# A change to a kernel

A Trainium2 kernel in raw Bass. Each change is traced through the code before it is run; then its result is given, and at the end why.

## The inputs

From the reference program:

~~~python
D_MODEL = 1024
BATCH = 1
SEQ = 512
DEPTH = 2
GRID_W = 64
CTX_LEN = 256
HEAD_DIM = 64
MIX_WIDTH = D_MODEL
GROUP_WIDTH = MIX_WIDTH // 2
N_Q_HEADS = GROUP_WIDTH // HEAD_DIM
N_KV_HEADS = N_Q_HEADS // 4
KV_WIDTH = N_KV_HEADS * HEAD_DIM
HYENA_WIDTH = GROUP_WIDTH
HYENA_ORDER = 2
HYENA_SHORT_CONV = 3
HYENA_EMB = 33
HYENA_HIDDEN = 64
HYENA_DECAY_TARGET = 1e-2
HYENA_SHORT_DECAY_PCT = 0.3
HYENA_LONG_DECAY_PCT = 1.5
Q_BLOCK = 128
WINDOW = 128
NA_ROWS = 8
NA_COLS = 16
ROPE_THETA = 10000.0
EPS = 1e-6
NEG_INF = -1e30
N_EVEN = (DEPTH + 1) // 2
N_ODD = DEPTH // 2
EVEN_SPLITS = (GROUP_WIDTH, KV_WIDTH, KV_WIDTH, (HYENA_ORDER + 1) * HYENA_WIDTH, GROUP_WIDTH, HYENA_WIDTH)
ODD_SPLITS = (GROUP_WIDTH, KV_WIDTH, KV_WIDTH, GROUP_WIDTH, GROUP_WIDTH, GROUP_WIDTH, GROUP_WIDTH, GROUP_WIDTH)
IN_WIDTH = sum(EVEN_SPLITS)
DH = 64
QBLK = 128
NSA_HEADS = 8
NSA_GROUPS = 2
NSA_R = NSA_HEADS // NSA_GROUPS
L_CMP = 32
D_CMP = 16
CMP_HIDDEN = 128
L_SLC = 64
N_SEL = 8
def setup_inputs(seed=0):
    out = dict(first_inputs(seed))
    for name, value in second_inputs(seed + 1).items():
        if name != "x":
            out[name + "_2"] = value
    return out
def setup_inputs(seed=0):
    import zlib
    import numpy as np
    out = dict(_drawn_inputs(seed))
    spreads = {}
    factors = {'glob_q_norm': 8.0,
     'glob_k_norm': 8.0,
     'win_q_norm': 8.0,
     'win_k_norm': 8.0,
     'win_sink': 8.0,
     'nat_q_norm': 8.0,
     'nat_k_norm': 8.0,
     'nat_rpb': 8.0,
     'cmp_pe_2': 8.0,
     'mla_q_norm_2': 8.0,
     'mla_kv_norm_2': 8.0}
    for name, (base, spread) in spreads.items():
        noise = np.random.default_rng([zlib.crc32(name.encode()), seed]).standard_normal(out[name].shape)
        drawn = base * np.exp(spread * noise) if base else spread * noise
        out[name] = jnp.asarray(drawn.astype(out[name].dtype))
    for name, factor in factors.items():
        out[name] = (out[name] * factor).astype(out[name].dtype)
    return out
~~~

## The kernel

This version passes the check below. Parts that the changes do not touch are left out, as marked.

~~~python
import math
import numpy as np
import concourse.bass as bass
from concourse import mybir
from concourse.alu_op_type import AluOpType as ALU
F32 = mybir.dt.float32
F32R = mybir.dt.float32r
ACT = mybir.ActivationFunctionType
AX = mybir.AxisListType
FAR = 1e30
HIGH = 3e38
EPS = 1e-6
# ... lines 13 to 15 left out
XR = 3328
RAW = XR + 6144
HL = RAW + 4096
BIG = HL + 8192
# ... lines 20 to 27 left out
    def next(self):
        self.n += 1
        return self.sem, self.n
    def last(self):
        return self.sem, self.n
# ... lines 33 to 37 left out
        self.sem, self.n, self.results, self.at = nc.alloc_semaphore(name), 0, results, None
    def step(self):
        self.n += 1
        self.at = (self.sem, self.n)
        return self.sem, 1
    def event(self):
        up = self.results.up()
        self.at = (self.results.sem, self.results.sent)
        return up
# ... lines 47 to 54 left out
def bcast(ap, at, n):
    dims = [list(d) for d in ap.ap]
    dims.insert(at, [0, n])
    return bass.AP(ap.tensor, ap.offset, dims)
def rows(w, r0, kt, c0, c1):
    return w[r0:r0 + 128 * kt, c0:c1].rearrange("(k p) n -> p k n", p=128)
def program(nc, D, out):
# ... lines 62 to 65 left out
    PS = nc.alloc_psum_tensor("PS", [128, 8, 512], F32)
    mm = Signal(nc, "psum_ready")
    dv, ac, gp = Signal(nc, "dve_result"), Signal(nc, "act_result"), Signal(nc, "pool_result")
    vl, al, gl = Lane(nc, "dve_order", dv), Lane(nc, "act_order", ac), Lane(nc, "pool_order", gp)
# ... lines 70 to 72 left out
    def sb(off, *dims):
        lo, hi, place = [p for p in places if p[0] <= off][-1]
        assert off + math.prod(dims) <= hi
        x = place[:, off - lo:off - lo + math.prod(dims)]
        if len(dims) == 2:
            x = x.rearrange("p (a b) -> p a b", a=dims[0])
        if len(dims) == 3:
            x = x.rearrange("p (a b c) -> p a b c", a=dims[0], b=dims[1])
        return x
# ... lines 82 to 84 left out
    def grid(base, n, *dims):
        s = math.prod(dims)
        return [sb(base + i * s, *dims) for i in range(n)]
# ... lines 88 to 96 left out
        after = [mm.last(), vl.at, al.at, gl.at]
# ... lines 98 to 118 left out
        i, at = len(chunks), list(at)
# ... lines 120 to 128 left out
        before = chunks[i - 2]["count"] if i > 1 else 0
# ... lines 130 to 144 left out
    def wide(w, c0, split, place=None):
        chunk([rows(w, 0, 8, c0, c0 + 256)], (8, 256), split, place)
    def wide_pairs(w, c0, place=None):
# ... lines 148 to 155 left out
    for i, c0 in enumerate([0, 256, 512, 2304, 2560, 768, 1024, 1280, 1536, 1792, 2048, 2816, 3072]):
        if c0 in PAIRS:
# ... lines 158 to 164 left out
    for c0 in range(0, 3328, 256):
        if c0 in PAIRS:
# ... lines 167 to 180 left out
        for c0, c1 in [(1304, 1560), (1560, 1816)]:
# ... lines 182 to 184 left out
        for c0, c1 in [(1848, 2104), (2104, 2360), (2360, 2616)]:
# ... lines 186 to 211 left out
    def act_split(i):
        x = chunks[i]
        a.wait_ge(*x["loaded"])
# ... lines 215 to 276 left out
    small = cst(512)
# ... lines 278 to 281 left out
    aff = [cst(8, 2, 2) for l in range(2)]
# ... lines 283 to 293 left out
    X = sb(XR, 6, 1024)
# ... lines 295 to 300 left out
    def start():
# ... lines 302 to 308 left out
        def pool():
# ... lines 310 to 317 left out
            g.memset(sc_, 0.0).then_inc(*gl.step())
        def act():
            a.wait_ge(*ld_c.all())
            a.activation(ctmp, cT, ACT.Tanh, scale=0.5).then_inc(*al.event())
            a.wait_ge(*half)
            a.activation(c4[:, :, 0:2], ctmp, ACT.Copy).then_inc(*al.event())
        def dve():
# ... lines 325 to 334 left out
            v.tensor_tensor(c4[:, :, 2:4], ctmp, c4[:, :, 0:2].bitcast(F32), ALU.subtract).then_inc(*vl.event())
# ... lines 336 to 343 left out
    def act_sqrt(t1, x, ready):
        a.wait_ge(*ready)
        a.activation(t1, x, ACT.Sqrt).then_inc(*al.event())
    def dve_rsqrt(r, x, t1, rooted):
        v.wait_ge(*rooted)
# ... lines 349 to 357 left out
    def load_x(after):
        for tok in after:
            g.wait_ge(*tok)
# ... lines 361 to 372 stand in the diff
                    *(al.event() if t == 5 else al.step()))
            act_sqrt(small[:, 16:22], small[:, 0:6], mean)
        def dve():
            v.wait_ge(*squared)
            v.tensor_scalar(small[:, 0:6], small[:, 0:6], 1.0 / 1024, EPS, ALU.mult, ALU.add).then_inc(*vl.event())
            dve_rsqrt(small[:, 8:14], small[:, 0:6], small[:, 16:22], rooted).then_inc(*vl.step())
            v.wait_ge(*vl.at)
            v.wait_ge(*loaded)
            for t in range(6):
                m = v.tensor_scalar(xn[:, t, :], X[:, t, :], small[:, 8 + t:9 + t], None, ALU.mult)
            m.then_inc(*vl.event())
        act()
        dve()
        return done
    unfolded = []
    def ada_step(l, n):
        w, tw, i = take(False)
        b = bank()
        free, full = psum_free[b], mm.next()
# ... lines 392 to 405 left out
    def ada_fold():
        while unfolded:
# ... lines 408 to 419 left out
            v.tensor_tensor(ada[l][:, 2 * n:2 * n + 2, :], PS[:, b, 0:4].rearrange("p (a b) -> p a b", a=2),
                            bcast(bada[l][:, 2 * n:2 * n + 2], 2, 2), ALU.add).then_inc(*vl.event())
    def modulation(l):
        done = dv.next()
        v.wait_ge(*vl.at)
        v.tensor_scalar(aff[l][:, :, :, 0], ada[l][:, 8:16, :], 1.0, None, ALU.add).then_inc(*vl.step())
        v.wait_ge(*vl.at)
        v.tensor_tensor(aff[l][:, :, :, 0], aff[l][:, :, :, 0], bcast(ng[l], 2, 2), ALU.mult).then_inc(*vl.step())
        v.wait_ge(*vl.at)
        v.tensor_copy(aff[l][:, :, :, 1], ada[l][:, 0:8, :]).then_inc(*vl.event())
        return done
    def gates(l, dst):
        work = []
# ... lines 433 to 458 left out
    def modulated(l, hT, xn, tmp, ready, t_mod):
        work = []
# ... lines 461 to 465 left out
        def tensor():
            for tok in ready:
                pe.wait_ge(*tok)
            for k, c, ts, b, free, full, value, low in work:
                pe.wait_ge(*free)
                for n, t in enumerate(ts):
                    m = pe.transpose(PS[:, b, n * 128:n * 128 + 128], xn[:, t, k * 128:k * 128 + 128], ident[:, :])
                m.then_inc(*mm.up())
        def act():
            a.wait_ge(*t_mod)
            for i, (k, c, ts, b, free, full, value, low) in enumerate(work):
                n = len(ts) * 128
# ... lines 478 to 484 stand in the diff
                             scale=aff[l][:, k, c, 0:1]).then_inc(*al.event())
        def dve():
            v.wait_ge(*t_mod)
            for k in range(8):
                for i in (2 * k, 2 * k + 1):
# ... lines 490 to 495 stand in the diff
                    v.tensor_tensor(hT[1][:, k, c * 512:c * 512 + n], tmp[i % len(tmp)][:, 0:n],
                                    hT[0][:, k, c * 512:c * 512 + n].bitcast(F32), ALU.subtract).then_inc(*vl.event())
        tensor()
        act()
        dve()
    def project3(x, tiles, n, parts, between=None):
        w, tw, i = take()
        half = len(tiles) // 2 if between else len(tiles)
        pe.wait_ge(*tw)
        project3_tiles(w, x, tiles[:half], n, parts)
        if between:
            between()
            project3_tiles(w, x, tiles[half:], n, parts)
        used(i, mm.last())
    def project3_tiles(w, x, tiles, n, parts):
        work = []
# ... lines 512 to 536 left out
    def project_from(w, tw, kt, c0, n, hT, tiles, dst_of, first=(), scale=None):
        work = []
# ... lines 539 to 550 left out
        def dve():
            for t, b, free, on_v, full, _ in work:
                if on_v:
# ... lines 554 to 556 left out
                    else:
                        v.tensor_scalar(dst_of(t), PS[:, b, 0:n], scale, None, ALU.mult).then_inc(*vl.event())
# ... lines 559 to 569 left out
        work = []
# ... lines 571 to 590 left out
    def project_silu(spans, hT, dst_of, tmp, between=None):
        w, tw, i = take()
# ... lines 593 to 598 left out
    def silu_strip(w, j, spans, hT, dst, tmp):
        work = []
# ... lines 601 to 609 left out
        def act():
            a.wait_ge(*vl.at)
            for i, (t0, n, b, free, full, tanh, out_) in enumerate(work):
# ... lines 613 to 615 left out
                a.activation(tmp[:, 0:n], PS[:, b, 0:n], ACT.Tanh, scale=0.5).then_inc(*al.event())
# ... lines 617 to 624 left out
    def head_norm(Q, tiles, nh, gain, t_gain, tmp, q_heads, after):
        ss, rr, t1 = small[:, 0:6 * nh], small[:, 128:128 + 6 * nh], small[:, 256:256 + 6 * nh]
        i, j = tiles[0] * nh, (tiles[-1] + 1) * nh
        mean, rooted = dv.next(), ac.next()
        def act():
            act_sqrt(t1[:, i:j], ss[:, i:j], mean)
        def dve():
            for tok in after:
                v.wait_ge(*tok)
            for t in tiles:
                v.wait_ge(*vl.at)
                v.tensor_tensor(tmp[:, 0:nh * 64], Q(t), Q(t), ALU.mult).then_inc(*vl.step())
                v.wait_ge(*vl.at)
                v.tensor_reduce(ss[:, t * nh:t * nh + nh], tmp[:, 0:nh * 64].rearrange("p (h d) -> p h d", d=64), AX.X,
                                ALU.add).then_inc(*vl.step())
            v.wait_ge(*vl.at)
            v.tensor_scalar(ss[:, i:j], ss[:, i:j], 1.0 / 64, EPS, ALU.mult, ALU.add).then_inc(*vl.event())
            dve_rsqrt(rr[:, i:j], ss[:, i:j], t1[:, i:j], rooted).then_inc(*vl.step())
            if q_heads:
                r3 = rr[:, i:j].rearrange("p (t h) -> p t h", h=nh)[:, :, 0:q_heads]
                v.wait_ge(*vl.at)
                v.tensor_scalar(r3, r3, -0.125, None, ALU.mult).then_inc(*vl.step())
            v.wait_ge(*t_gain)
            for t in tiles:
                q = Q(t).rearrange("p (h d) -> p h d", d=64)
                v.wait_ge(*vl.at)
                v.tensor_tensor(q, q, bcast(rr[:, t * nh:t * nh + nh], 2, 64), ALU.mult).then_inc(*vl.step())
                v.wait_ge(*vl.at)
                v.tensor_tensor(Q(t), Q(t), gain, ALU.mult).then_inc(*vl.step())
        act()
        dve()
    def dve_rope(Q, tiles, nh, tmp):
        for t in tiles:
            q = Q(t).rearrange("p (h d two) -> p h d two", d=32, two=2)
            x0, x1 = q[:, :, :, 0], q[:, :, :, 1]
            c, s = bcast(cos1[:, t, :], 1, nh), bcast(sin1[:, t, :], 1, nh)
            u = [tmp[:, i * nh * 32:(i + 1) * nh * 32].rearrange("p (h d) -> p h d", d=32) for i in range(4)]
            v.wait_ge(*vl.at)
            v.tensor_tensor(u[0], x0, c, ALU.mult)
            v.tensor_tensor(u[1], x1, s, ALU.mult)
            v.tensor_tensor(u[2], x0, s, ALU.mult)
            v.tensor_tensor(u[3], x1, c, ALU.mult).then_inc(*vl.step())
# ... lines 667 to 673 stand in the diff
            for t in range(nt):
                b = bank()
                work.append((n, t, w, tw, b, psum_free[b], mm.next(), dv.next(), gp.next()))
                psum_free[b] = work[-1][7]
                used(i, work[-1][6])
                if turned and n == 3 and t:
                    turns[t - 1] = plan_turn(t - 1)
        if turned:
            turns[nt - 1] = plan_turn(nt - 1)
        def turn(t, added):
            pe.wait_ge(*added)
            tensor_turn(turns[t])
        def tensor():
            for tok in ready:
                pe.wait_ge(*tok)
            for i, (n, t, w, tw, b, free, full, gated, added) in enumerate(work):
# ... lines 690 to 696 left out
            if turned:
                turn(nt - 1, work[-1][8])
        def dve():
            for tok in ready:
                v.wait_ge(*tok)
            for i, (n, t, w, tw, b, free, full, gated, added) in enumerate(work):
                if turned and n == 3 and t == 2:
# ... lines 704 to 707 left out
                v.tensor_tensor(tmp[i % 2], PS[:, b, 0:256], GB[0 if t < 4 else 1][:, n * 256:n * 256 + 256], ALU.mult
                                ).then_inc(*vl.event())
                if n == 3 and t - 1 in turns:
                    dve_turn_low(turns[t - 1])
            if turned:
                dve_turn_low(turns[nt - 1])
# ... lines 714 to 719 stand in the diff
                g.wait_ge(*gated)
                g.tensor_tensor(x, x, tmp[i % 2], ALU.add).then_inc(*gl.event())
        tensor()
# ... lines 723 to 725 left out
    def transposed(blocks):
        work = []
# ... lines 728 to 731 left out
        def tensor():
            for srcs, dsts, b, free, on_v, full, _ in work:
                pe.wait_ge(*free)
                for i, x in enumerate(srcs):
                    m = pe.transpose(PS[0:x.shape[1], b, i * 128:i * 128 + 128], x, ident[:, :])
# ... lines 737 to 755 left out
    def paired_attention(jobs, P, PT, banks=1, ready=(), extra=None):
        steps, end = [], 0
        for n, j in enumerate(jobs):
            nq, nk = j["nq"], len(j["keys"])
# ... lines 760 to 795 left out
        sc, tr, pv, mx, ex, rr, nv, nb, pt = {}, {}, {}, {}, {}, {}, {}, {}, {}
        final, last_turn = {}, {}
        for what, n, i in order:
# ... lines 799 to 819 left out
            elif what == "turn":
# ... lines 821 to 825 left out
                if i == len(j["keys"]) - 1 and j["nq"]:
                    p_free[j["buffer"]] = tr[n, i, 1][4]
            elif what == "values":
# ... lines 829 to 831 left out
                if i == len(j["keys"]) - 1 and j.get("final"):
                    on_v = j["final"]["gated"] or dve_turn()
                    final[n] = (on_v, (dv if on_v else ac).next())
# ... lines 835 to 840 stand in the diff
        def tensor():
            for tok in ready:
                pe.wait_ge(*tok)
            for what, n, i in order:
                j = jobs[n]
                if what == "scores":
                    free, bs, full, _ = sc[n, i]
# ... lines 848 to 853 left out
                elif what == "turn":
                    pcol, nk, q0, q1, vals = j["keys"][i]
                    if i == 0 and not j["nq"]:
# ... lines 857 to 867 left out
                elif what == "values":
                    free, full = pv[n, i]
                    pcol, nk, q0, q1, vals = j["keys"][i]
# ... lines 871 to 879 left out
        def dve():
            for what, n, i in order:
                j = jobs[n]
                if what == "scores":
                    plain, biased = j["segs"](i)
                    v.wait_ge(*vl.at)
                    v.wait_ge(*sc[n, i][2])
                    for h in range(2):
                        st, ps, Pq = j["st"], scores_of(n, i, h), j["P"][h][i]
                        m, x = st[:, 0, h, i:i + 1], None
                        if plain:
                            c0, c1 = plain
                            x = v.tensor_reduce(m, ps[:, c0:c1], AX.X, ALU.min)
                        for k, (c0, c1, bias) in enumerate(biased):
                            if x:
                                x.then_inc(*vl.step())
                                v.wait_ge(*vl.at)
                            if sc[n, i][3]:
                                v.wait_ge(*sc[n, i][3])
# ... lines 899 to 905 stand in the diff
                elif what == "norm":
                    r = j["st"][:, 2, :, i:i + 1]
                    v.wait_ge(*ex[n, i, 1])
# ... lines 909 to 912 left out
                    if j.get("gate") is not None:
# ... lines 914 to 919 left out
                    c0, c1 = j["columns"](i)
                    x = j["P"][0][i][:, c0:c1]
                    v.tensor_scalar(x, x, j["st"][:, 2, 0, i:i + 1], None, ALU.mult).then_inc(*vl.event())
                elif what == "turn":
                    free, b, slot, slot_free, full = tr[n, i, 0]
                    pcol, nk, q0, q1, vals = j["keys"][i]
# ... lines 926 to 928 left out
                    v.tensor_copy(PT[slot][0:nk, q0 * 128:q1 * 128], PS[0:nk, b, q0 * 128:q1 * 128]).then_inc(*vl.event())
                elif what == "values" and i == len(j["keys"]) - 1 and n in final and final[n][0]:
# ... lines 931 to 935 left out
                    else:
                        v.tensor_copy(f["dst"], PS[:, 7, f["c0"]:f["c1"]]).then_inc(*vl.event())
                elif what == "extra":
                    extra["steps"][i](v, None)
        def act():
            for what, n, i in order:
                j = jobs[n]
                if what == "scores":
                    plain, biased = j["segs"](i)
                    for h in range(2):
                        st, ps, Pq = j["st"], scores_of(n, i, h), j["P"][h][i]
                        m = st[:, 1 if biased else 0, h, i:i + 1]
                        a.wait_ge(*mx[n, i, h])
                        if sc[n, i][3]:
                            a.wait_ge(*sc[n, i][3])
                        k = 2
                        if plain:
                            c0, c1 = plain
                            x = a.activation(Pq[:, c0:c1], ps[:, c0:c1], ACT.Exp, bias=m, scale=-1.0,
                                             accum_out=st[:, k, h, i:i + 1])
                            k += 1
                        if biased:
                            c0, c1 = biased[0][0], biased[-1][1]
                            x = a.activation(Pq[:, c0:c1], Pq[:, c0:c1], ACT.Exp, bias=m, scale=-1.0,
                                             accum_out=st[:, k, h, i:i + 1])
# ... lines 961 to 964 left out
                elif what == "norm" and i == j["tiles"][-1]:
                    a.wait_ge(*rr[n, i])
                    c0, c1 = j["columns"](i)
                    x = j["P"][1][i][:, c0:c1]
                    a.activation(x, x, ACT.Copy, scale=j["st"][:, 2, 1, i:i + 1]).then_inc(*al.event())
                elif what == "turn":
                    free, b, slot, slot_free, full = tr[n, i, 1]
                    pcol, nk, q0, q1, vals = j["keys"][i]
# ... lines 973 to 977 left out
                elif what == "values" and i == len(j["keys"]) - 1 and n in final and not final[n][0]:
                    f = j["final"]
                    a.wait_ge(*pv[n, i][1])
                    a.activation(f["dst"], PS[:, 7, f["c0"]:f["c1"]], ACT.Copy).then_inc(*al.event())
                elif what == "extra":
                    extra["steps"][i](None, a)
        def pool():
            for what, n, i in order:
# ... lines 986 to 988 left out
                if what == "norm" and i != j["tiles"][-1]:
                    g.wait_ge(*rr[n, i])
                    c0, c1 = j["columns"](i)
                    x = j["P"][1][i][:, c0:c1]
                    g.tensor_scalar(x, x, j["st"][:, 2, 1, i:i + 1], None, ALU.mult).then_inc(*gl.event())
# ... lines 994 to 997 left out
    def paired_job(nq, scores, segs, keys, first=True, last=True, causal=False, **more):
        def columns(q):
            plain, biased = segs(q)
            ends = ([plain[0], plain[1]] if plain else []) + [c for x in biased for c in x[0:2]]
            return min(ends), max(ends)
        sums = 0
        if nq:
            sums = (segs(0)[0] is not None) + bool(segs(0)[1]) + (more.get("sink") is not None)
        return dict(nq=nq, scores=scores, segs=segs, keys=keys, first=first, last=last, causal=causal, columns=columns,
                    sums=sums, **more)
# ... lines 1008 to 1015 left out
    def filter_mlp():
        loaded = ld_net.all()
        work, order = {}, []
# ... lines 1019 to 1024 left out
        def tensor():
            pe.wait_ge(*loaded)
# ... lines 1027 to 1036 left out
        def dve():
            v.wait_ge(*loaded)
            for layer, side in order:
# ... lines 1040 to 1049 left out
                v.tensor_scalar(k, k, 12582912.0, None, ALU.subtract).then_inc(*vl.step())
# ... lines 1051 to 1056 left out
            for o in range(2):
# ... lines 1058 to 1061 left out
                v.tensor_tensor(bw, fw, bw, ALU.subtract).then_inc(*vl.step())
                v.wait_ge(*vl.at)
                v.tensor_copy(fw, scl[0:64, :]).then_inc(*vl.step())
        def act():
            a.wait_ge(*loaded)
# ... lines 1067 to 1077 left out
        work = []
# ... lines 1079 to 1107 left out
        x.o, x.nt, x.st, x.at, x.s, x.d, x.Tr, x.Ti = o, nt, 4 // nt, at, s_, d_, Tr, Ti
        x.bn = bank()
        held.add(x.bn)
        x.free = psum_free[x.bn]
        return x
    def strip(x, k, ready):
# ... lines 1114 to 1118 left out
        squared, summed = gp.next(), mm.next()
        last = k == x.nt - 1
# ... lines 1121 to 1128 left out
        before = sq_read[-2] if len(sq_read) > 1 else vl.at
        sq_read.append(summed)
        def tensor():
# ... lines 1132 to 1141 left out
            pe.wait_ge(*squared)
# ... lines 1143 to 1149 left out
        def pool():
# ... lines 1151 to 1153 left out
            g.tensor_tensor(u, x.s[:, k, :], x.s[:, k, :], ALU.mult).then_inc(*gl.step())
            g.wait_ge(*gl.at)
            g.tensor_tensor(sq2, x.d[:, k, :], x.d[:, k, :], ALU.mult).then_inc(*gl.step())
            g.wait_ge(*gl.at)
            g.tensor_tensor(u, u, sq2, ALU.add).then_inc(*gl.event())
# ... lines 1159 to 1172 left out
    def tap_norm(x):
        mean, rooted = dv.next(), ac.next()
# ... lines 1175 to 1179 left out
        dve_rsqrt(r, y, root, rooted).then_inc(*vl.step())
# ... lines 1181 to 1192 left out
    def scale_spectrum(x):
        b = bank()
        free, full, copied = psum_free[b], mm.next(), ac.next()
        psum_free[b] = copied
        x.scaled = [(dv.next(), gp.next()) for k in range(x.nt)]
        before = [vl.at, gl.at]
# ... lines 1199 to 1214 left out
        def pool():
            g.wait_ge(*copied)
            for k in range(x.nt):
                g.tensor_tensor(x.Ti[:, k, :], x.Ti[:, k, :], scl, ALU.mult).then_inc(*gl.event())
# ... lines 1219 to 1243 left out
        at = D["decay1"][n * 128:n * 128 + 128, :] if n < 4 else D["decay2"][n * 128 - 512:n * 128 - 384, :]
# ... lines 1245 to 1250 left out
    tn = normed(X, sb(BIG + 17408, 1024), tx)
# ... lines 1252 to 1291 left out
    hT = (rounded("h0_high", BIG, 8, 768), rounded("h0_low", BIG + 21504, 8, 768))
    yT = sb(BIG + 6144, 8, 768)
    UC = sb(BIG + 12288, 6, 1536)
    QK = sb(XR, 6, 640)
    VV = sb(XR + 3840, 6, 128)
    g10 = sb(XR + 4608, 640)
    uct = grid(BIG + 27648, 2, 768)
    gtmp = sb(XR + 5248, 512)
    tmp10 = sb(BIG + 29184, 1280)
# ... lines 1301 to 1309 left out
    g.dma_start(g10, bcast(D["g10_0"], 0, 128)).then_inc(*ld_l.up())
    g.dma_start(cw, D["convT"]).then_inc(*ld_l.up())
    t_gain = ld_l.all()
# ... lines 1313 to 1316 left out
    for c in (0, 256):
        project3(hT, range(6), 256, lambda t, c=c: [(QK[:, t, c:c + 256], 0, 256)], ada1)
    project3(hT, range(6), 256, lambda t: [(QK[:, t, 512:640], 0, 128), (VV[:, t, :], 128, 128)], ada1)
# ... lines 1320 to 1330 stand in the diff
        for t0, nt in ((0, 4), (4, 2)):
            b, on_v = bank(), dve_turn()
            x["turns"].append((t0, nt, b, psum_free[b], on_v, mm.next(), (dv if on_v else ac).next()))
            psum_free[b] = x["turns"][-1][6]
    def tensor_strip(x):
        for i, (t0, nt, b, free, on_v, full, _) in enumerate(x["turns"]):
# ... lines 1337 to 1347 left out
        for t0, nt, b, free, on_v, full, _ in x["turns"]:
# ... lines 1349 to 1352 left out
        for t0, nt, b, free, on_v, full, _ in x["turns"]:
# ... lines 1354 to 1356 left out
    def conv_strip(w, s):
# ... lines 1358 to 1364 left out
        strips.append(dict(ct=ct, pieces=pieces))
# ... lines 1366 to 1373 left out
        def act():
            for i, (t0, nn, b, free, full, _, _) in enumerate(pieces):
# ... lines 1376 to 1378 left out
                a.activation(u[:, t0:t0 + nn], PS[:, b, 0:nn], ACT.Identity, bias=cw[:, ct, 3:4],
                             scale=cw[:, ct, 1:2]).then_inc(*al.event())
# ... lines 1381 to 1395 left out
    a.wait_ge(*t_gain)
    v.wait_ge(*t_gain)
    for n in range(6):
        w, tw, i = take()
        pe.wait_ge(*tw)
        conv_strip(w, 0)
# ... lines 1402 to 1408 stand in the diff
    dve_strip(strips[11])
    project_silu(ALL, hT, lambda j: yT[:, 6 + j, :], gtmp)
    ada_fold()
# ... lines 1412 to 1414 left out
    for tok in f:
        g.wait_ge(*tok)
    g.dma_start(dftf, D["dftf"].rearrange("(k p) n -> p k n", p=128)).then_inc(*ld_dft.up())
# ... lines 1418 to 1423 stand in the diff
    t_q = transposed([([QK[:, t0 + t, j * 128:j * 128 + 128] for t in range(nt)],
                       [(qT[:, j, c0:c0 + nt * 128], 0, 128)]) for j in range(4) for c0, t0, nt in TOKENS])
    v.wait_ge(*mm.last())
    a.wait_ge(*mm.last())
    jobs = []
    for nq, q00, kts in ((4, 0, range(6)), (2, 4, (4, 5))):
        k0, nk = kts[0] * 128, len(kts) * 128
        for pair in range(4):
            def sc(q, pair=pair, q00=q00, k0=k0, nk=nk):
# ... lines 1433 to 1439 stand in the diff
    tiles = grid(BIG + 21504, 12, 768) + grid(XR, 4, 768)
    paired_attention(jobs, tile_pairs(tiles), grid(BIG + 3840, 4, 512) + grid(XR + 4608, 2, 512), banks=2, ready=t_k + t_q)
    f = barrier()
# ... lines 1443 to 1450 left out
    dsk = grid(BIG + 29696, 2, 512)
# ... lines 1452 to 1454 left out
    for o in range(2):
# ... lines 1456 to 1461 left out
        a.dma_start(dsk[o], bcast(D["hy_skip"][o], 0, 128)).then_inc(*ld_skip.up())
    g.wait_ge(*ld_skip.all())
    def forward(w, tw, nt, st, t0, Zr, Zi, Tr, Ti, loads, ready):
        work = []
        before = [vl.at, gl.at, mm.last()]
# ... lines 1467 to 1473 left out
        def tensor():
            pe.wait_ge(*tw)
            for k, halves, _, _, _ in work:
                for dst, half, b, free, full, _ in halves:
                    pe.wait_ge(*free)
                    for t in range(nt):
                        if ready and k == 0 and half == 0:
                            pe.wait_ge(*ready[t])
# ... lines 1482 to 1491 left out
        def pool():
            for k, halves, started, cross, _ in work:
# ... lines 1494 to 1496 left out
                g.tensor_tensor(tmpb, Zr[:, k, :], Ti[:, k, :], ALU.mult).then_inc(*gl.event())
        def dve():
            for k, halves, started, cross, _ in work:
# ... lines 1500 to 1511 left out
                v.tensor_tensor(Zr[:, k, :], tmpa, Zi[:, k, :], ALU.subtract).then_inc(*vl.step())
# ... lines 1513 to 1525 left out
    def inverse(lhs, tw, nt, t0, o, Zr, Zi):
        bs = [bank() for _ in range(nt)]
        frees = [psum_free[b] for b in bs]
        full = mm.next()
        work = []
# ... lines 1531 to 1533 left out
        before = vl.at
        def tensor():
# ... lines 1536 to 1538 left out
            for k in range(nt):
                pe.wait_ge(*products[Zr.shape[1]][k])
# ... lines 1541 to 1544 left out
        def pool():
            g.wait_ge(*before)
            for t, b, skipped, scaled, done in work:
                if t > 1:
                    g.wait_ge(*work[t - 2][4])
                g.tensor_tensor((tmpb, sc4)[t % 2], UC[:, t0 + t, 0:512], dsk[o], ALU.mult).then_inc(*gl.event())
# ... lines 1551 to 1565 left out
        tw = ld_dft.all()
# ... lines 1567 to 1579 left out
    def hyena_gate():
        work = []
# ... lines 1582 to 1592 left out
        def dve():
            for j, c0, nt, t0, b, free, full, _ in work:
                y = yT[:, 4 + j, c0:c0 + nt * 128]
                v.wait_ge(*full)
                v.scalar_tensor_tensor(y, PS[:, b, 0:nt * 128], 0.5, y, ALU.mult, ALU.mult).then_inc(*vl.event())
        tensor()
        dve()
    hyena_gate()
    GB = [sb(BIG, 1024), sb(BIG + 1024, 1024)]
# ... lines 1602 to 1608 stand in the diff
    oh = sb(T5B + 8, 640)
    ut = sb(T5B + 704, 640)
    scr = nc.dram_tensor("t5_rows", [8, 128 * 640], F32)
    ld_scr, ld_rel = Loads(nc, "bias_rows_stored"), Loads(nc, "bias_table_loaded")
    def t5_rows():
        negated = dv.next()
        work = []
        for c0, n in ((0, 512), (512, 128)):
# ... lines 1617 to 1631 left out
        tensor()
        a.wait_ge(*work[1][5])
        a.dma_start(bass.AP(scr, 0, [[81920, 8], [640, 128], [1, 640]]), bcast(ut[0:8, :], 1, 128)).then_inc(*ld_scr.up())
# ... lines 1635 to 1641 stand in the diff
    Vw = sb(BIG + 14080, 6, 128)
    QKn = sb(BIG + 14848, 6, 1024)
    Vn = sb(BIG + 20992, 6, 512)
    kp = sb(BIG + 24064, 768)
    tmp16 = sb(BIG + 27648, 1280)
    g10 = sb(BIG + 28928, 640)
    g16 = sb(BIG + 29568, 1024)
# ... lines 1649 to 1651 left out
    g.dma_start(sink, bcast(D["win_sink"], 0, 128)).then_inc(*ld_misc.up())
    g.dma_start(cm, D["cmask"]).then_inc(*ld_misc.up())
    g.dma_start(g10, bcast(D["g10_1"], 0, 128)).then_inc(*ld_l.up())
    g.dma_start(g16, bcast(D["g16"], 0, 128)).then_inc(*ld_l.up())
    t_gain = ld_l.all()
    v.wait_ge(*ld_xs.all())
    split_next()
    modulated(1, hT, sb(BIG + 14848, 6, 1024), grid(BIG + 22016, 3, 512), [tn], t_mod1)
# ... lines 1660 to 1662 left out
    v.tensor_scalar(sink, sink, -1.0, None, ALU.mult).then_inc(*vl.event())
    f = barrier()
    for c in (0, 256):
# ... lines 1666 to 1687 stand in the diff
    v.memset(tab[0:64, :], FAR).then_inc(*vl.event())
    g.wait_ge(*filled)
    g.dma_start(tab[0:32, :], D["t5"]).then_inc(*ld_rel.up())
    g.dma_start(oh[0:33, :], D["onehot"]).then_inc(*ld_rel.up())
    g.dma_start(sb(BIG + 3328, 384), D["wmask"]).then_inc(*ld_wm.up())
    g.dma_start(X[:, 0:4, :], xrows).then_inc(*ld_xs.up())
    GB = [sb(HL + 4864, 1024)]
    gates(1, GB)
# ... lines 1696 to 1700 left out
    kTn = grid(BIG + 12288, 2, 768) + grid(XR + 4096, 2, 768)
    transposed([([QKw[:, t0 + t, 512:640] for t in range(nt)], [(kp[:, c0:c0 + nt * 128], 0, 128)])
# ... lines 1703 to 1713 left out
    jobs = []
    for pair in range(4):
        def span(q):
            return max(0, q - 1), min(4, q + 2)
        def sc(q, pair=pair):
# ... lines 1719 to 1721 left out
            return [(c0, nn, [(qTw[p:p + 64, pair, q * 128:q * 128 + 128], kp[p:p + 64, k:k + nn]) for p in (0, 64)])
# ... lines 1723 to 1726 left out
            return None, [(512 - n, 768, [wmz[:, 640 - n:896]] * 2) if q < 3 else (256, 768, [wmz[:, 0:512]] * 2)]
        keys = [(lambda q, c=kt * 128: c if q < 3 else c - 256, 128, 0, 4, [Vw[:, kt, 0:64], Vw[:, kt, 64:128]])
                for kt in (4, 5)]
# ... lines 1730 to 1735 stand in the diff
    def load_bias(pair):
        for h in range(2):
            g.dma_start(rp[pair % 2 * 2 + h], D["rpx"][2 * pair + h]).then_inc(*ld_rp[pair % 2].up())
    def mask_bias(pair):
        g.wait_ge(*ld_rp[pair % 2].all())
        for h in range(2):
            x = rp[pair % 2 * 2 + h]
            m = g.tensor_tensor(x, bcast(cm, 1, 15), x, ALU.subtract)
        m.then_inc(*bias_made.up())
    for pair in range(4):
        def pool(q, mx, n, pair=pair):
            if q == 0 and pair < 3:
                if pair:
                    g.wait_ge(*mx[n - 1, 3, 1])
                load_bias(pair + 1)
            if q == 2 and pair < 3:
                mask_bias(pair + 1)
        def sc(q, pair=pair):
            return [(c0, n, [(qTn[p:p + 64, pair, q * 128:q * 128 + 128], kTn[pair][p:p + 64, c0:c0 + n]) for p in (0, 64)])
                    for c0, n in ((0, 512), (512, 256))]
        def segs(q, pair=pair):
            s = 7 - 2 * q
            return None, [(0, 512, [rp[pair % 2 * 2 + h][:, s:s + 8, :].rearrange("p a b -> p (a b)") for h in range(2)]),
                          (512, 768, [wmz[:, 0:256]] * 2)]
        jobs.append(paired_job(4, sc, segs,
                               [(lambda q, c=kt * 128: c, 128, 0, 4,
# ... lines 1762 to 1768 stand in the diff
    def evac_token():
        return [dv.last(), ac.last()]
    xTt = rounded("xT", XT_HL, 2, 8, 512)
# ... lines 1772 to 1783 left out
    def load_gb(n, after):
# ... lines 1785 to 1787 left out
        g.dma_start(gb[0], bcast(D["ln_g_2"][l, i], 0, 128)).then_inc(*ld_gb.up())
        g.dma_start(gb[1], bcast(D["ln_b_2"][l, i], 0, 128)).then_inc(*ld_gb.up())
# ... lines 1790 to 1797 left out
        for t, h, b, free, full, hi, lo in work:
# ... lines 1799 to 1804 left out
        for t, h, b, free, full, hi, lo in work:
# ... lines 1806 to 1809 left out
        for t, h, b, free, full, hi, lo in work:
# ... lines 1811 to 1828 left out
    g.memset(T5C, FAR).then_inc(*gl.step())
    g.wait_ge(*gl.at)
# ... lines 1831 to 1834 left out
    m.then_inc(*gl.step())
    def project3_T(strips, scale=1.0, early=None):
        w, tw, i = early or take()
        work = []
        for c0, m, dsts in strips:
# ... lines 1840 to 1867 left out
    def residual(products, n, more=True, scale=ALPHA, eps=LN_EPS, fill={}):
        res, var, root, ready, turns, full = {}, {}, {}, {}, {}, {}
# ... lines 1870 to 1882 left out
        def dve_sum(t, h):
            x, mv = X[:, t, h * 512:h * 512 + 512], small[:, t * 32:t * 32 + 32]
            v.wait_ge(*full[t, h])
            v.scalar_tensor_tensor(x, x, scale, PS[:, products[t, h][0], :], ALU.mult, ALU.add).then_inc(*vl.event())
        def dve_stats(t, h):
            v.wait_ge(*res[t, h])
            v.bn_stats(small[:, t * 32 + h * 6:t * 32 + h * 6 + 6], X[:, t, h * 512:h * 512 + 512]).then_inc(*vl.step())
        def dve_norm(t):
# ... lines 1891 to 1897 left out
            v.scalar_tensor_tensor(X[:, t, :], X[:, t, :], mv[:, 12:13], gb[0], ALU.subtract, ALU.mult).then_inc(*vl.step())
# ... lines 1899 to 1908 left out
        def act_root(t):
            mv = small[:, t * 32:t * 32 + 32]
            a.wait_ge(*var[t])
            a.activation(mv[:, 16:17], mv[:, 14:15], ACT.Sqrt, scale=-(2 ** (2 / 3))).then_inc(*al.event())
        def turn(t):
            for i in range(2):
                pe.wait_ge(*ready[t][i])
# ... lines 1916 to 1973 left out
    for l in range(2):
# ... lines 1975 to 1996 left out
        g.memset(vc2, 0.0).then_inc(*gl.step())
        t_zero = gp.next()
        g.memset(kcp, 0.0).then_inc(*gl.event())
# ... lines 2000 to 2029 left out
        def hidden(kv, cc_read):
            w, tw, i = take()
            b = bank()
            free, added, full, copied, inner, tanh, gelu = psum_free[b], dv.next(), mm.next(), dv.next(), dv.next(), \
# ... lines 2034 to 2037 left out
            def tensor():
# ... lines 2039 to 2041 left out
                pe.wait_ge(*added)
# ... lines 2043 to 2071 left out
            def act():
                a.wait_ge(*inner)
                a.activation(hy, hy, ACT.Tanh, scale=math.sqrt(2.0 / math.pi)).then_inc(*al.event())
# ... lines 2075 to 2078 left out
        def compressed(kv, gx, t_gx):
            hidT = hidT_[:, kv, :]
            b, b2_ = bank(), bank()
            free, full, turned = psum_free[b], mm.next(), dv.next()
            free2, full2, out_ = psum_free[b2_], mm.next(), dv.next()
            psum_free[b], psum_free[b2_] = turned, out_
            def tensor():
# ... lines 2086 to 2088 left out
                pe.wait_ge(*turned)
# ... lines 2090 to 2113 left out
        def branch_gates():
            tanh = ac.next()
            def act():
                a.wait_ge(*vl.at)
                a.activation(gt, gt, ACT.Tanh, scale=0.5).then_inc(*al.event())
# ... lines 2119 to 2195 left out
        jobs = []
        for pair in range(4):
            heads = (pair, pair + 4)
            for br in (1, 2):
                def sc(q, pair=pair, br=br):
# ... lines 2201 to 2229 left out
        for c0 in (0, 256):
            project3(xT, range(4), 256, lambda t, c0=c0: [(cq[:, t, c0:c0 + 256], 0, 256)])
        def latent_norm():
            squared, mean, rooted, done = ac.next(), dv.next(), ac.next(), dv.next()
# ... lines 2234 to 2267 left out
        w, tw, i = take()
        used(i, project_from(w, tw, 3, 0, 384, cT_, range(4), lambda t: qm[:, t, :], t_cT, -(96 ** -0.5)))
        t_qm = evac_token()
        w, tw, i = take()
# ... lines 2272 to 2314 left out
        jobs = []
        for j in range(2):
            def sc(q, j=j):
# ... lines 2318 to 2400 left out
        jobs = []
        for j in range(2):
            def sc(q, j=j):
# ... lines 2404 to 2560 left out
        jobs = []
        for j in range(2):
            def sc(q, j=j):
# ... lines 2564 to 2570 left out
        w, tw, i = take()
# ... lines 2572 to 2715 left out
    c0 = np.clip(col - 8, 0, 48)
# ... lines 2717 to 2732 left out
def layouts(I):
    f = np.float32
    L = {}
# ... lines 2736 to 2740 left out
    L["g16"] = np.concatenate([np.tile(I["nat_q_norm"][0], 8), np.tile(I["nat_k_norm"][0], 8)])
# ... lines 2742 to 2745 left out
    at = np.arange(64)[None, :] - np.arange(64)[:, None] + 63
# ... lines 2747 to 2764 left out
def kernel(**inputs):
    import concourse.bacc as bacc
    from concourse.bass_utils import run_bass_kernel_spmd
    I = {k: np.asarray(v) for k, v in inputs.items()}
# ... lines 2769 to 2778 left out
~~~

## The check

Each version is built for the chip and then run in the instruction-level simulator with its race detector on. The run must end, and the outputs must be finite and agree with the reference within bounds. A version can fail by a data race, a semaphore race, a deadlock, NaN or inf, wrong values, a read of memory that it has not written, or a refusal by the build. The simulator fills memory that was never written with NaN and refuses most reads of bytes that still belong to an earlier tile. The race detector takes semaphore waits and drains, with what follows from them, as order. Queue order serves between TensorE's matmuls and transposes, except in the row-tile case below; on another engine it does not order a compute instruction's write after an earlier compute instruction's read, whatever the distance. It also counts as data races, when nothing orders them, two engines on one PSUM bank and 32-partition quadrant, reads included; two matmuls from different row tiles of one tiling mode into one bank and quadrant; and two Pool instructions in which different Q7 cores both read or both write the same 16 partitions, the cores being counted from each operand's start partition. A wait on an engine's compute instruction covers its earlier compute instructions. Most reads of SBUF or PSUM bytes last written under another tensor's name are refused, padding included.

## Change 1, to the kernel above

~~~diff
--- before.py
+++ after.py
@@ -361,12 +361,14 @@
         g.dma_start(X[:, 0:4, :], D["x"].rearrange("(t p) d -> p t d", p=128)).then_inc(*ld_x.up())
         g.dma_start(X[:, 4:6, :], D["ctx"].rearrange("(t p) d -> p t d", p=128)).then_inc(*ld_x.up())
         return ld_x.all()
-    def normed(xn, junk, loaded):
-        squared, rooted, mean = ac.next(), ac.next(), dv.next()
+    def normed(xn, junk, loaded, squared=None):
+        have = squared is not None
+        squared = squared or ac.next()
+        rooted, mean = ac.next(), dv.next()
         done = dv.next()
         def act():
             a.wait_ge(*loaded)
-            for t in range(6):
+            for t in [] if have else range(6):
                 if t:
                     a.wait_ge(*al.at)
                 a.activation(junk, X[:, t, :], ACT.Square, accum_out=small[:, t:t + 1]).then_inc(
@@ -478,7 +480,9 @@
                 a.wait_ge(*full)
                 if c == 0:
                     a.activation(hT[0][:, k, 0:512], PS[:, b, :], ACT.Identity, bias=aff[l][:, k, 0, 1:2],
-                                 scale=aff[l][:, k, 0, 0:1]).then_inc(*al.step())
+                                 scale=aff[l][:, k, 0, 0:1]).then_inc(*(al.event() if k % 2 else al.step()))
+                    if k % 2:
+                        continue
                 if i >= len(tmp):
                     a.wait_ge(*work[i - len(tmp)][7])
                 a.activation(tmp[i % len(tmp)][:, 0:n], PS[:, b, 0:n], ACT.Identity, bias=aff[l][:, k, c, 1:2],
@@ -490,6 +494,14 @@
                     c = i % 2
                     n = len(work[i][2]) * 128
                     v.wait_ge(*work[i][6])
+                    if c == 0 and k % 2:
+                        b, x = work[i][3], tmp[i % len(tmp)][:, 0:n]
+                        v.wait_ge(*work[i - len(tmp)][7])
+                        v.scalar_tensor_tensor(x, PS[:, b, 0:n], aff[l][:, k, 0, 0:1], hT[0][:, k, 0:n].bitcast(F32),
+                                               ALU.mult, ALU.subtract).then_inc(*vl.step())
+                        v.wait_ge(*vl.at)
+                        v.tensor_scalar(hT[1][:, k, 0:n], x, aff[l][:, k, 0, 1:2], None, ALU.add).then_inc(*vl.event())
+                        continue
                     if c:
                         v.tensor_copy(hT[0][:, k, 512:768], tmp[i % len(tmp)][:, 0:256]).then_inc(*vl.step())
                         v.wait_ge(*vl.at)
@@ -667,7 +679,7 @@
             v.wait_ge(*vl.at)
             v.tensor_tensor(x0, u[0], u[1], ALU.subtract)
             v.tensor_tensor(x1, u[2], u[3], ALU.add).then_inc(*vl.step())
-    def out_proj(yT, nt, GB, ready, tmp, turned=False):
+    def out_proj(yT, nt, GB, ready, tmp, turned=False, junk=None):
         work, turns = [], {}
         for n in range(4):
             w, tw, i = take(False)
@@ -714,6 +726,11 @@
         def act():
             for t in sorted(turns):
                 act_turn(turns[t])
+            for n, t, w, tw, b, free, full, gated, added in work[3 * nt:] if junk is not None else []:
+                a.wait_ge(*added)
+                if t:
+                    a.wait_ge(*al.at)
+                a.activation(junk, X[:, t, :], ACT.Square, accum_out=small[:, t:t + 1]).then_inc(*al.step())
         def pool():
             for i, (n, t, w, tw, b, free, full, gated, added) in enumerate(work):
                 x = X[:, t, n * 256:n * 256 + 256]
@@ -835,6 +852,8 @@
                     psum_free[7] = final[n][1]
             elif what == "extra":
                 extra["plan"](i)
+        def shaped(x, like):
+            return x if len(like.shape) == 2 else x.rearrange("p (a b) -> p a b", b=like.shape[2])
         def scores_of(n, i, h):
             bs = sc[n, i][1][h]
             return PS[:, bs[0]:bs[0] + banks, :].rearrange("p a b -> p (a b)")
@@ -899,7 +918,8 @@
                             if j.get("bias_ready"):
                                 v.wait_ge(*j["bias_ready"])
                             low = HIGH if j.get("sink") is None else j["sink"][h]
-                            x = v.tensor_tensor_reduce(out=Pq[:, c0:c1], in0=ps[:, c0:c1], in1=bias[h], scale=1.0,
+                            x = v.tensor_tensor_reduce(out=shaped(Pq[:, c0:c1], bias[h]), in0=shaped(ps[:, c0:c1], bias[h]),
+                                                       in1=bias[h], scale=1.0,
                                                        scalar=m if plain or k else low, op0=ALU.add, op1=ALU.min,
                                                        accum_out=st[:, int(k == len(biased) - 1), h, i:i + 1])
                         x.then_inc(*vl.event())
@@ -1320,11 +1340,13 @@
     t_q, t_kv = ac.last(), dv.last()
     v.wait_ge(*ld_spill.all())
     a.wait_ge(*ld_spill.all())
+    def tile_norm(t):
+        head_norm(lambda t: QK[:, t, :], [t], 10, g10, t_gain, tmp10, 8, [t_q, t_kv])
+        if t < 4:
+            dve_rope(lambda t: QK[:, t, :], [t], 10, tmp10)
     for n in range(2):
-        head_norm(lambda t: QK[:, t, :], range(2 * n, 2 * n + 2), 10, g10, t_gain, tmp10, 8, [t_q, t_kv])
-        dve_rope(lambda t: QK[:, t, :], range(2 * n, 2 * n + 2), 10, tmp10)
         project_silu(ALL, hT, lambda j, n=n: yT[:, 2 * n + j, :], gtmp, ada1)
-    head_norm(lambda t: QK[:, t, :], range(4, 6), 10, g10, t_gain, tmp10, 8, [])
+        tile_norm(n)
     strips = []
     def turn_strip(x):
         x["turns"] = []
@@ -1402,7 +1424,10 @@
         ada1()
         conv_strip(w, 1)
         used(i, mm.last())
+        if n % 2:
+            tile_norm(2 + n // 2)
     project_silu(ALL, hT, lambda j: yT[:, 4 + j, :], gtmp, ada1)
+    tile_norm(5)
     turn_strip(strips[11])
     tensor_strip(strips[11])
     act_strip(strips[11])
@@ -1418,6 +1443,8 @@
     g.dma_start(dftg, D["dftg"].rearrange("(k p) n -> p k n", p=128)).then_inc(*ld_dft.up())
     qT = sb(BIG, 4, 768)
     kp = sb(BIG + 3072, 768)
+    zeros = sb(BIG + 5888, 256)
+    v.memset(zeros, 0.0).then_inc(*vl.step())
     TOKENS = ((0, 0, 4), (512, 4, 2))
     t_k = transposed([([QK[:, t0 + t, 512:640] for t in range(nt)], [(kp[:, c0:c0 + nt * 128], 0, 128)])
                       for c0, t0, nt in TOKENS])
@@ -1433,7 +1460,7 @@
                 c = (q00 + q) * 128
                 return [(c0, min(512, nk - c0), [(qT[p:p + 64, pair, c:c + 128], kp[p:p + 64, k0 + c0:k0 + min(c0 + 512, nk)])
                                                  for p in (0, 64)]) for c0 in range(0, nk, 512)]
-            jobs.append(paired_job(nq, sc, lambda q, nk=nk: ((0, nk), []),
+            jobs.append(paired_job(nq, sc, lambda q, nk=nk: (None, [(0, nk, [bcast(zeros, 1, nk // 256)] * 2)]),
                                    [(lambda q, c=kt * 128 - k0: c, 128, 0, nq, [VV[:, kt, 0:64], VV[:, kt, 64:128]])
                                     for kt in kts],
                                    final=yfinal(yT[:, pair, q00 * 128:(q00 + nq) * 128], nq * 128)))
@@ -1602,7 +1629,8 @@
     gates(0, GB)
     v.wait_ge(*tx)
     g.wait_ge(*tx)
-    out_proj(yT, 6, GB, [dv.last(), ac.last()], grid(BIG + 2048, 2, 256))
+    out_proj(yT, 6, GB, [dv.last(), ac.last()], grid(BIG + 2048, 2, 256), junk=sb(BIG + 12288, 1024))
+    t_squares = al.at
     f = barrier()
     T5B = HL + 5888
     tab = sb(T5B, 8)
@@ -1635,7 +1663,7 @@
     xrows = nc.dram_tensor("x_rows", [512, 1024], F32).ap().rearrange("(t p) d -> p t d", p=128)
     ld_xs = Loads(nc, "x_stored")
     g.dma_start(xrows, X[:, 0:4, :]).then_inc(*ld_xs.up())
-    tn = normed(sb(BIG + 14848, 6, 1024), sb(BIG + 12288, 1024), gl.at)
+    tn = normed(sb(BIG + 14848, 6, 1024), None, gl.at, t_squares)
     hT = (rounded("h1_high", BIG, 8, 768), rounded("h1_low", XR, 8, 768))
     yT = sb(BIG + 6144, 8, 512)
     QKw = sb(BIG + 10240, 6, 640)
@@ -1666,22 +1694,30 @@
         project3(hT, range(4), 256, lambda t, c=c: [(QKw[:, t, c:c + 256], 0, 256)])
     project3(hT, range(6), 256, lambda t: [(QKw[:, t, 512:640], 0, 128), (Vw[:, t, :], 128, 128)])
     t_q, t_kv = ac.last(), dv.last()
+    def tile_norm_w(t):
+        if t < 4:
+            head_norm(lambda t: QKw[:, t, :], [t], 10, g10, t_gain, tmp16, 8, [t_q, t_kv])
+            dve_rope(lambda t: QKw[:, t, :], [t], 10, tmp16)
+        else:
+            head_norm(lambda t: QKw[:, t, 512:640], [4, 5], 2, g10[:, 512:640], t_gain, tmp16, 0, [])
+    def tile_norm_n(t):
+        if t < 4:
+            head_norm(lambda t: QKn[:, t, :], [t], 16, g16, t_gain, tmp16, 8, [n_q, n_kv])
+        else:
+            head_norm(lambda t: QKn[:, t, 512:1024], [4, 5], 8, g16[:, 512:1024], t_gain, tmp16, 0, [])
+    for c in (0, 256, 512, 768):
+        project3(hT, range(4 if c < 512 else 6), 256, lambda t, c=c: [(QKn[:, t, c:c + 256], 0, 256)])
+        tile_norm_w(c // 256)
+    n_q, n_kv = ac.last(), dv.last()
     for n in range(2):
         c = n * 256
-        head_norm(lambda t: QKw[:, t, :], range(2 * n, 2 * n + 2), 10, g10, t_gain, tmp16, 8, [t_q, t_kv])
-        dve_rope(lambda t: QKw[:, t, :], range(2 * n, 2 * n + 2), 10, tmp16)
-        project3(hT, range(4), 256, lambda t, c=c: [(QKn[:, t, c:c + 256], 0, 256)])
-    head_norm(lambda t: QKw[:, t, 512:640], range(4, 6), 2, g10[:, 512:640], t_gain, tmp16, 0, [])
-    for c in (512, 768):
-        project3(hT, range(6), 256, lambda t, c=c: [(QKn[:, t, c:c + 256], 0, 256)])
-    t_q, t_kv = ac.last(), dv.last()
-    for n in range(2):
-        c = n * 256
-        head_norm(lambda t: QKn[:, t, :], range(2 * n, 2 * n + 2), 16, g16, t_gain, tmp16, 8, [t_q, t_kv])
         project3(hT, range(6), 256, lambda t, c=c: [(Vn[:, t, c:c + 256], 0, 256)])
-    head_norm(lambda t: QKn[:, t, 512:1024], range(4, 6), 8, g16[:, 512:1024], t_gain, tmp16, 0, [])
+        tile_norm_n(n)
+    tile_norm_w(4)
     for n in range(4):
         project_silu([(0, 512)], hT, lambda j, n=n: yT[:, 2 * n + j, :], gtmp)
+        if n < 3:
+            tile_norm_n(n + 2)
     f = barrier()
     ld_wm = Loads(nc, "window_mask_loaded")
     filled = dv.next()
@@ -1730,6 +1766,7 @@
         keys += [(lambda q, kt=kt: 512 + (kt - min(2, q) - (2 if q < 3 else 0)) * 128, 128, max(0, kt - 1), min(4, kt + 2),
                   [Vw[:, kt, 0:64], Vw[:, kt, 64:128]]) for kt in range(4)]
         jobs.append(paired_job(4, sc, segs, keys, sink=[sink[:, h:h + 1] for h in (pair, pair + 4)],
+                               pool=lambda q, mx, n, pair=pair: mask_bias(0) if pair == 2 and q == 0 else None,
                                final=yfinal(yT[:, pair, :], 512)))
     bias_made = Signal(nc, "bias_masked")
     biases = [bias_made.next() for pair in range(4)]
@@ -1762,7 +1799,6 @@
                                  [Vn[:, kt, h * 64:h * 64 + 64] for h in (2 * pair, 2 * pair + 1)]) for kt in range(6)],
                                bias_ready=biases[pair], pool=pool, final=yfinal(yT[:, 4 + pair, :], 512)))
     load_bias(0)
-    mask_bias(0)
     paired_attention(jobs, tile_pairs(grid(BIG + 14848, 8, 768) + grid(BIG + 24832, 8, 768)),
                      grid(BIG + 10240, 4, 512) + grid(BIG + 2048, 2, 512), banks=2)
     f = barrier()
~~~

### Trace

1. The hunks in the diff's order.
 - `normed`: takes an optional `squared` token. When one is given, the six Square activations are skipped.
 - `modulated`, ACT: for odd k and c == 0 ACT writes only `hT[0]`, with the event on that instruction, then `continue`.
 - `modulated`, DVE: for the same items DVE reads `PS[:, b]`, writes `tmp[i % len(tmp)]` and writes `hT[1]`.
 - `out_proj`: new `junk`. ACT squares X tile by tile into `small[:, t]`.
 - `paired_attention`: `shaped` gives the DVE operands a three-dimensional form.
 - Layer 0 norms: `tile_norm(t)`, one tile at a time, moved among `project_silu` and the conv strips.
 - `zeros` at BIG + 5888, 256 columns, is the bias of the global attention jobs.
 - Call sites: `out_proj(..., junk=sb(BIG + 12288, 1024))`, `t_squares`, and `normed(..., None, gl.at, t_squares)`.
 - Layer 1 norms: `tile_norm_w` and `tile_norm_n`, reordered.
 - `mask_bias(0)` moves into the Pool callback of window job 2.

2. `normed` and `out_proj`. The squares of step n == 3 are `work[3 * nt:]`, six items for nt = 6. Each does `a.wait_ge(*added)`, and from t = 1 also `a.wait_ge(*al.at)`, so the shared `junk` is rewritten only after the previous activation has finished. Is every column block of X complete by then? Pool adds in work order, and a wait on an engine's compute instruction covers its earlier compute instructions, so n = 0..2 are covered. The last square's token is `al.at`, a (semaphore, count) pair, kept as `t_squares`; `normed` then waits on it through `squared`. `rooted` and `mean` are still consumed one each, and no ACT result is reserved for the squares. This closes on `squared = squared or ac.next()`.

3. ACT token count in `modulated`. `work[i][6]` is `value`, and DVE waits on it. For even k, or c == 1, the event is on the activation into `tmp`, as before. For odd k and c == 0, `al.event() if k % 2` raises it on the `hT[0]` write, and `continue` skips the second one. Each item still raises one ACT event, so the counts agree.

4. DVE token count in `modulated`. The new branch does one `vl.step()`, one wait, then one `vl.event()` on the write of `hT[1]`, and continues. The old path ended in one event per item too. The value is also right: (PS·scale − high) + bias is the low part. `scalar_tensor_tensor` has one PSUM tensor input and one SBUF input, within the one-PSUM-input limit.

5. The slot wait in that branch: `v.wait_ge(*work[i - len(tmp)][7])`. ACT guards its own version with `if i >= len(tmp):`; the DVE line has no guard. Is the index always non-negative? The loop is `for k in range(8)`, `for i in (2 * k, 2 * k + 1)`, with `c = i % 2`. The branch runs for k = 1, 3, 5, 7, hence i = 2, 6, 10, 14. The layer 1 call passes `grid(BIG + 22016, 3, 512)`, so `len(tmp)` is 3.
 - i = 2: the index is −1.
 - i = 6, 10 and 14: the indices are 3, 7 and 11.

6. What does index −1 select? The lists run over k in 0..7 and c in 0..1, 16 items, so Python returns `work[15]`, the item k = 7, c = 1. Element 7 is unpacked as `low`; ACT uses it as the token that frees a `tmp` slot, and the consumer of that slot is DVE's `tensor_tensor` with `.then_inc(*vl.event())`. So the token is a count on DVE's own result semaphore, raised when DVE ends item 15. The five lines that build `work` are left out, but that role is fixed by the printed waits and events.

7. Can anything else raise that count? DVE is at k = 1, i = 2. It has done items 0 and 1 and raised two of the sixteen `low` events of this call. The count of item 15 is fourteen events ahead, and each of them is raised by a DVE instruction that stands after this wait in DVE's own stream. `Signal.event` goes through `self.results`, which for `vl` is `dv`, so no other engine raises it. DVE therefore waits for its own later instruction and the wait cannot be met.

8. Do the others end up waiting as well? ACT's item 3 does not need item 2's slot: i = 3 waits for `work[0][7]`, which was raised. Item 4 waits for `work[1][7]`, raised. Item 5, k = 2 and c = 1, waits for `work[2][7]`, which DVE never raises. ACT stops there, the transposes stop once a bank is wanted again, and the run cannot end.

9. Layer 0 is called in lines left out, so its `len(tmp)` is not known. With 3 or more slots the same negative index arises and the stop comes in layer 0. With 2 slots i = 2 gives `work[0]` and layer 0 goes on. The layer 1 call is printed, so the stop is met there at the latest.

10. PSUM in the new branch. DVE now reads `PS[:, b]` after ACT's `value`. If the left-out planning line frees the bank on `work[-1][6]`, PE may transpose into it while DVE still reads, and ACT no longer waits on DVE for that item. Two engines on one bank and quadrant is a collision, by the Trainium skill's PSUM page. If it frees on element 7 there is no such race. The line is left out, so this remains a possibility, and it could be met ahead of the stop only if layer 0 gets past item 2.

11. `zeros` and `shaped`. `kp` ends at BIG + 3840, the PT grid of four 512s ends at BIG + 5888, `zeros` ends at BIG + 6144, and yT starts there. `bcast(zeros, 1, nk // 256)` has shape [P, 3, 256] for nk = 768 and [P, 1, 256] for 256; `shaped` splits `Pq` and `ps` with b = 256, giving the same shapes. `memset` carries `vl.step()`, and the score path waits for `vl.at` before reading. With no plain segment m sits at index 1, and the single biased pass writes `st[:, 1, ...]`, as ACT expects. This closes.

12. Norm order. Layer 0: `tile_norm(0)` and `(1)`, then n = 1, 3, 5 give 2 + n // 2 = 2, 3, 4, then 5. All six tiles are covered, and rope runs for t < 4. Layer 1: c // 256 gives w tiles 0..3, then 4 takes [4, 5]; n tiles are 0, 1, then 2, 3, 4. `n_q, n_kv` are taken after the four QKn projections and before the first `tile_norm_n`. Coverage is complete.

13. `mask_bias(0)`. The lambda runs inside `paired_attention`, after `mask_bias` and `bias_made` exist and after `load_bias(0)`. It is the first rise of `bias_made`, matching `biases[0]`. Pairs 1 to 3 follow from job 4 on, so the order holds. DVE first needs it at job 4, while Pool meets it at job 2.

14. Weighing. The unguarded `work[i - len(tmp)]` with i = 2 and three slots makes DVE wait for its own sixteenth event, on every schedule. The bank release in step 10 is only possible, resting on an unseen line. The forecast is a hang in `modulated`, in layer 0 if its grid has three slots or more, otherwise in layer 1.

Verdict before the run: it deadlocks (chance of passing: 3 in 100).

### Result

The version deadlocked.

~~~text
DeadlockException: Deadlock detected!
simulate(): machine quiescent with 55 timeline(s) still parked — deadlock:
  core 0 I-1224: parked on SemWait { wait: SyncWait { sync_type: semaphore, id: 101, ant_name: Some("dve_result"), wait_mode: sem_ge_imm, wait_value: Some(73), wait_reg: None }, receive_overhead_ns: 29 }
  core 0 I-1246: parked on Devi
~~~

## Trying a fix

Steps 5 to 7 found it: with i = 2 and three slots, `work[-1]` is a future DVE event, which fits a run that stops with a `dve_result` wait parked. The cut message names no engine. Waits against step 10's possible early bank release are added too.

~~~diff
--- before.py
+++ after.py
@@ -469,9 +469,16 @@
             for tok in ready:
                 pe.wait_ge(*tok)
+            late = {}
             for k, c, ts, b, free, full, value, low in work:
                 pe.wait_ge(*free)
+                if b in late:
+                    pe.wait_ge(*late.pop(b))
                 for n, t in enumerate(ts):
                     m = pe.transpose(PS[:, b, n * 128:n * 128 + 128], xn[:, t, k * 128:k * 128 + 128], ident[:, :])
                 m.then_inc(*mm.up())
+                if c == 0 and k % 2:
+                    late[b] = low
+            for b in late:
+                psum_free[b] = late[b]
         def act():
             a.wait_ge(*t_mod)
@@ -497,5 +504,6 @@
                     if c == 0 and k % 2:
                         b, x = work[i][3], tmp[i % len(tmp)][:, 0:n]
-                        v.wait_ge(*work[i - len(tmp)][7])
+                        if i >= len(tmp):
+                            v.wait_ge(*work[i - len(tmp)][7])
                         v.scalar_tensor_tensor(x, PS[:, b, 0:n], aff[l][:, k, 0, 0:1], hT[0][:, k, 0:n].bitcast(F32),
                                                ALU.mult, ALU.subtract).then_inc(*vl.step())
~~~

The guard leaves only waits on earlier items, so DVE reaches its sixteen `low` events and ACT goes on. `late` holds each bank until DVE's own PSUM read has ended, both within the call and for the next user. `low` never depends on a later transpose, so no cycle arises, and no event count or space changes. The risk is a further fault in the moved norms or the early squares, which the stop hid. Chance of passing: 66 in 100.

The patched version passed the check.

The run confirms the guard and the patched version as a whole; it was not run on a chip. The patch cures the stop. The waits through `late` rest on a guess at the left-out release line, were not tested alone and are not shown to be needed. They make sure that PE's reuse of those banks waits for DVE's `low`. The change itself is kept whole.

## Why change 1 failed

The rule that decides the case: a wait for a slot must name an event that can come before it, and the first `len(tmp)` items of a call have no earlier item to wait for. In Python a negative index no lower than minus the list's length does not fail; it picks an item from the end of the list. ACT's own line, guarded by `if i >= len(tmp):`, protected the earlier kernel, in which DVE wrote no `tmp` slot here.

A chip would hang too: the debugging page of the Trainium skill names unsatisfiable semaphore waits as a cause of hangs (not run).

The trace in hindsight. The forecast was right. Steps 5 to 7 decided it, and their arithmetic holds on recount: i = 2, 6, 10, 14 give −1, 3, 7, 11 with three slots. Step 7 names `Signal.event`, but `vl` is built as a `Lane`, and `event` with its `self.results` belongs to that class; the step's conclusion stands.

Step 9 left the layer open, and the message closes it. Before layer 1, DVE raises at least 16 events in layer 0's `modulated`, 48 for the maxima of 24 query tiles in attention, and 24 in `out_proj`, 88 in all. A wait for 73 that is still parked therefore belongs to layer 0, whose grid then has three slots or more.

Step 10's doubt stays open: the patched version orders the bank's reuse after DVE's read, so its pass does not show whether the left-out release line already did.

To carry over. When a slot-reuse wait is indexed by `i - len(tmp)`, check on each engine that the first trips do not reach it with a negative index, since that can select an item from the end of the list, whose token may come only after the wait, perhaps from the waiting engine itself.
